# A change to a kernel

A Trainium2 kernel in Tile. Each change is traced through the code before it is run; then its result is given, and at the end why.

## The inputs

From the reference program:

~~~python
D_MODEL = 2048
BATCH = 1
SEQ = 256
DEPTH = 2
N_A_LAYERS = DEPTH // 2
N_B_LAYERS = DEPTH - N_A_LAYERS
CHUNK = 128
A_WIDTH = D_MODEL
A_GROUPS = 8
A_GROUP_DIM = A_WIDTH // A_GROUPS
HEAD_DIM = 64
N_Q_HEADS = D_MODEL // HEAD_DIM
N_KV_HEADS = 4
Q_PER_KV = N_Q_HEADS // N_KV_HEADS
WINDOW = 128
ROPE_THETA = 10000.0
D_FF = 4 * D_MODEL
LN_EPS = 1e-5
DEEPNORM_ALPHA = (2.0 * DEPTH) ** 0.25
DEEPNORM_BETA = (8.0 * DEPTH) ** -0.25
kernel_name = "yoco_sgu_swa_sink_deepnorm_trunk"
_drawn_inputs = setup_inputs
def setup_inputs(seed: int = 0) -> dict:
    key = jax.random.key(seed)
    ks = jax.random.split(key, 20)
    f32 = jnp.float32
    def nrm(k, shape, scale):
        return jax.random.normal(k, shape, f32) * scale
    x = jax.random.normal(ks[0], (BATCH, SEQ, D_MODEL), f32)
    a_w_in = nrm(ks[1], (N_A_LAYERS, D_MODEL, 2 * A_WIDTH), D_MODEL ** -0.5)
    a_b_in = nrm(ks[2], (N_A_LAYERS, 2 * A_WIDTH), 0.02)
    a_ln_v_g = 1.0 + nrm(ks[3], (N_A_LAYERS, A_WIDTH), 0.02)
    a_ln_v_b = nrm(ks[4], (N_A_LAYERS, A_WIDTH), 0.02)
    a_w_s = nrm(ks[5], (N_A_LAYERS, A_GROUPS, CHUNK, CHUNK), CHUNK ** -0.5)
    a_b_s = 1.0 + nrm(ks[6], (N_A_LAYERS, A_GROUPS, CHUNK), 0.1)
    a_w_out = nrm(ks[7], (N_A_LAYERS, A_WIDTH, D_MODEL), DEEPNORM_BETA * A_WIDTH ** -0.5)
    w_k = nrm(ks[8], (D_MODEL, N_KV_HEADS * HEAD_DIM), D_MODEL ** -0.5)
    w_v = nrm(ks[9], (D_MODEL, N_KV_HEADS * HEAD_DIM), DEEPNORM_BETA * D_MODEL ** -0.5)
    kv_w = jnp.concatenate([w_k, w_v], axis=-1)
    kv_b = nrm(ks[10], (2 * N_KV_HEADS * HEAD_DIM,), 0.02)
    b_w_q = nrm(ks[11], (N_B_LAYERS, D_MODEL, N_Q_HEADS * HEAD_DIM), D_MODEL ** -0.5)
    b_b_q = nrm(ks[12], (N_B_LAYERS, N_Q_HEADS * HEAD_DIM), 0.02)
    b_sinks = nrm(ks[13], (N_B_LAYERS, N_Q_HEADS), 1.0)
    b_w_o = nrm(ks[14], (N_B_LAYERS, N_Q_HEADS * HEAD_DIM, D_MODEL),
                DEEPNORM_BETA * (N_Q_HEADS * HEAD_DIM) ** -0.5)
    mlp_w_up = nrm(ks[15], (DEPTH, D_MODEL, D_FF), DEEPNORM_BETA * D_MODEL ** -0.5)
    mlp_w_down = nrm(ks[16], (DEPTH, D_FF, D_MODEL), DEEPNORM_BETA * D_FF ** -0.5)
    ln_g = 1.0 + nrm(ks[17], (DEPTH, 2, D_MODEL), 0.02)
    ln_b = nrm(ks[18], (DEPTH, 2, D_MODEL), 0.02)
    return {"x": x, "a_w_in": a_w_in, "a_b_in": a_b_in, "a_ln_v_g": a_ln_v_g,
            "a_ln_v_b": a_ln_v_b, "a_w_s": a_w_s, "a_b_s": a_b_s, "a_w_out": a_w_out,
            "kv_w": kv_w, "kv_b": kv_b, "b_w_q": b_w_q, "b_b_q": b_b_q,
            "b_sinks": b_sinks, "b_w_o": b_w_o, "mlp_w_up": mlp_w_up,
            "mlp_w_down": mlp_w_down, "ln_g": ln_g, "ln_b": ln_b}
def setup_inputs(seed=0):
    import zlib
    import numpy as np
    out = dict(_drawn_inputs(seed))
    spreads = {}
    factors = {'a_b_in': 8.0,
     'a_ln_v_g': 31.234,
     'a_ln_v_b': 31.882,
     'kv_b': 7.821,
     'b_b_q': 64.0,
     'b_sinks': 8.0,
     'a_b_s': 3.63,
     'b_w_q': 2.919}
    for name, (base, spread) in spreads.items():
        noise = np.random.default_rng([zlib.crc32(name.encode()), seed]).standard_normal(out[name].shape)
        drawn = base * np.exp(spread * noise) if base else spread * noise
        out[name] = __import__('jax').numpy.asarray(drawn.astype(out[name].dtype))
    for name, factor in factors.items():
        out[name] = (out[name] * factor).astype(out[name].dtype)
    return out
~~~

## The kernel

This version passes the check below. Parts that the changes do not touch are left out, as marked.

~~~python
from contextlib import ExitStack
from functools import partial
import numpy as np
import concourse.bass as bass
import concourse.tile as tile
from concourse import mybir
from concourse._compat import with_exitstack
from concourse.masks import make_identity
F32 = mybir.dt.float32
F32R = mybir.dt.float32r
AF = mybir.ActivationFunctionType
ALU = mybir.AluOpType
AX = mybir.AxisListType
P = 128
S = 256
NT = S // P
D = 2048
NK = D // P
DFF = 4 * D
CHUNKS = ((1024, 1),) * 7 + ((1024, 0),)
HD = 64
NQH = D // HD
NKV = 4
QPK = NQH // NKV
NG = 8
ALPHA = 4.0 ** 0.25
EPS = 1e-5
NEG = -3.0e38
TILE = 1024
RAW = 4
SLOTS = 5
EXTRA_SLOTS = 4
STATIONARY = (0, 7, 5, 4, 6, 2, 3)
HELD = (0, 2, 3, 4)
SCORES = (3, 5, 7)
FLIPS = (7, 9, 11)
VALUES = (9, 11, 13)
TAIL_LEAD = 6
TAIL_TURNS = (11, 12, 13, 13)
HEAD_LEAD = 8
HEAD_TURNS = (5, 7, 7, 8)
KV_TURNS = (4, 5, 6, 7)
def down_steps(groups, rounds):
    plain = [("plain", (n, i)) for n in range(2 * rounds, 4) for i in range(2 * groups)]
    if not rounds:
        return plain
    steps = []
    for part in (range(4), range(4, 7)):
        steps += [("strassen", (g, o)) for g in range(groups) for o in part]
    every = -(-len(steps) // len(plain))
    out = []
    for i, step in enumerate(steps):
        out.append(step)
        if (i + 1) % every == 0 and plain:
            out.append(plain.pop(0))
    return out + plain
class Weights:
    def __init__(self, tc, pool, wide, tiles, homes, operands):
        self.tc, self.nc, self.pool, self.wide = tc, tc.nc, pool, wide
        self.tiles, self.homes, self.operands = tiles, homes, operands
        self.others = []
        self.later = []
        self.borrowed, self.borrowed_from = [], 0
        self.raw, self.parts, self.held = {}, {}, []
        self.n_raw = self.n_split = self.n_used = 0
        self.free = {"w": SLOTS, "extra": 0}
        self.free_raw = RAW
        self.pairs = []
        self.extra, self.extra_end = None, 0
        self.in_order = False
    def lend(self, pool, end):
        self.extra, self.extra_end = pool, end
        self.free["extra"] = EXTRA_SLOTS
    def borrow(self, tile, first):
        self.borrowed, self.borrowed_from = [(tile[:, i, 0], tile[:, i, 1]) for i in range(4)], first
    def _place(self, n):
        if n >= self.borrowed_from and self.borrowed:
            return "borrowed", *self.borrowed.pop(0)
        for kind, pool, bufs in (("extra", self.extra, EXTRA_SLOTS), ("w", self.pool, SLOTS)):
            left = self.extra_end - n
            if self.free[kind] and (0 < left <= EXTRA_SLOTS or left > 2 * EXTRA_SLOTS
                                    if kind == "extra" else not 0 < left <= EXTRA_SLOTS):
                self.free[kind] -= 1
                return kind, *(pool.tile([P, TILE], F32R, tag=f"w_{part}", bufs=bufs, name=f"w_{part}")
                               for part in ("hi", "lo"))
        return None
    def ahead(self, n_split=None):
        nc = self.nc
        n_split = len(self.operands) if n_split is None else n_split
        while self.n_split < min(n_split, len(self.operands)):
            place = self._place(self.n_split)
            if place is None:
                break
            kind, hi, lo = place
# ... lines 95 to 109 left out
            self.n_split += 1
    def end(self, n):
        self.raw.pop(n)
        if self.homes[n] == "w":
            self.free_raw += 1
            return
        for pair in self.pairs:
            if n in pair[1]:
                pair[2].append(n)
        self.pairs = [pair for pair in self.pairs if len(pair[2]) < 2]
    def pieces(self, n):
        return [slice(0, TILE // 2), slice(TILE // 2, TILE)] if n == 0 else [slice(0, TILE)]
    def load(self, n):
        while self.n_raw < min(n, len(self.tiles)):
            if self.homes[self.n_raw] == "w":
# ... lines 125 to 127 left out
                raw = self.pool.tile([P, TILE], F32, tag="w_raw", bufs=RAW, name="w_raw")
            else:
                if not self.pairs or len(self.pairs[-1][1]) == 2:
                    if len(self.pairs) == 2:
                        break
                    self.pairs.append((self.wide.tile([P, 2, TILE], F32, tag="wide", name="w_wide"),
                                       [], []))
                pair, began, _ = self.pairs[-1]
                raw = pair[:, len(began)]
                began.append(self.n_raw)
            for s in self.pieces(self.n_raw):
                self.dma(raw[:, s], self.tiles[self.n_raw][:, s])
            self.raw[self.n_raw] = raw
            self.n_raw += 1
            if self.others:
                self.dma(*self.others.pop(0))
    def dma(self, out, in_):
        self.tc.keep_in_program_order(self.nc.sync.dma_start(out=out, in_=in_))
    def get(self, ahead=None):
        n = self.n_used
        self.n_used += 1
        self.ahead(None if ahead is None else n + 1 + ahead)
        self.load(len(self.tiles))
        for stages in self.later:
            stages.pop(0)()
        self.later[:] = [stages for stages in self.later if stages]
        hi, lo, kind = self.parts.pop(n)
        self.held.append(kind)
        return hi, lo
    def release(self):
        kind = self.held.pop(0)
        if kind != "borrowed":
            self.free[kind] += 1
@with_exitstack
def trunk(ctx: ExitStack, tc: tile.TileContext, t, out):
    nc = tc.nc
    const = ctx.enter_context(tc.tile_pool(name="const", bufs=1))
    wpool = ctx.enter_context(tc.tile_pool(name="wpool", bufs=1))
    big = ctx.enter_context(tc.tile_pool(name="big", bufs=1))
    bc = ctx.enter_context(tc.tile_pool(name="bc", bufs=2))
    work = ctx.enter_context(tc.tile_pool(name="work", bufs=2))
    small = ctx.enter_context(tc.tile_pool(name="small", bufs=2))
    psum = ctx.enter_context(tc.tile_pool(name="psum", bufs=2, space=bass.MemoryType.PSUM))
    tiles, homes, operands = [], [], []
    ends = {}
    def add_tiles(new):
        for w in new:
            tiles.append(w)
            homes.append("w")
            operands.append((len(tiles) - 1, None, (len(tiles) - 1,)))
    def add_down(width, rounds, down):
        groups = width // 512
        at = {}
        for kind, i in down_steps(groups, rounds):
            if kind == "plain":
                add_tiles([down.pop(0)])
                continue
            g, o = i
            for name in {0: ("B11",), 1: ("B22", "B12"), 5: ("B21",)}.get(o, ()):
                at[g, name] = len(tiles)
                tiles.append(down.pop(0))
                homes.append("wide" if name in ("B11", "B12") else "w")
            b11, b12, b22, b21 = (at.get((g, name)) for name in ("B11", "B12", "B22", "B21"))
            operands.append([(b11, None, ()),
                             (b22, (b11, b12), ()),
                             (b11, (b12, b22), ()),
                             (b12, (b11, b22), (b12, b22)),
                             (b11, None, ()),
                             (b21, (b11, b21), (b21,)),
                             (b11, None, (b11,))][o])
    def tiles_of(name):
        w = t[name]
        return [w[i] for i in range(w.shape[0])]
    for name in ("win_v", "win_u", "wout", "mlp0", "kv", "wq", "wo", "mlp1"):
        if name.startswith("mlp"):
            up, down = tiles_of("up" + name[3:]), tiles_of("down" + name[3:])
            for width, rounds in CHUNKS:
                n_up = width * D // (P * TILE)
                add_tiles(up[:n_up])
                del up[:n_up]
                add_down(width, rounds, down)
        else:
            some = tiles_of(name)
            if name == "wo":
                some = some[0:6] + some[8:14] + some[6:8] + some[14:]
            add_tiles(some)
        ends[name] = len(operands)
    weights = Weights(tc, wpool, bc, tiles, homes, operands)
    ident = const.tile([P, P], F32, name="ident")
    make_identity(nc, ident)
    half = const.tile([P, 1], F32, name="half")
    nc.gpsimd.memset(half, -0.5)
    warm = const.tile([P, 1], F32, name="warm")
    nc.scalar.activation(out=warm, in_=half, func=AF.Gelu)
    zeros = work.tile([P, 512], F32, tag="part", name="zeros")
    nc.vector.memset(zeros, 0.0)
    for n in range(2):
        ps = psum.tile([P, 512], F32, tag="aux", name="ps_w")
        nc.tensor.matmul(out=ps, lhsT=zeros[:, 0:P], rhs=zeros, start=True, stop=True)
    def load_wide(name):
        c = bc.tile([P, D], F32, tag="wide", name=f"b_{name}")
        for s in (slice(0, D // 2), slice(D // 2, D)):
            weights.others.append((c[:, s], t[name][:, s].partition_broadcast(P)))
        return c
    def high(dst_hi, src):
        nc.scalar.copy(out=dst_hi, in_=src)
    def low(dst_lo, src, dst_hi):
        nc.vector.tensor_tensor(out=dst_lo, in0=src, in1=dst_hi.bitcast(F32), op=ALU.subtract)
    def split(dst_hi, dst_lo, src):
        high(dst_hi, src)
        low(dst_lo, src, dst_hi)
    def by_halves(x):
        return lambda k, part, tok: x[:, k, part * S + tok * P:part * S + (tok + 1) * P]
    def by_pairs(x):
        return lambda k, part, tok: x[:, k // 2, part, k % 2 * NT + tok, :]
    def row_steps(stat, apart=None, nk=NK):
        if apart:
            ps = [psum.tile([P, 512], F32, tag=apart, name="ps_r") for tok in range(NT)]
        else:
            both = psum.tile([P, NT, 512], F32, tag="mm", name="ps_r")
            ps = [both[:, tok, :] for tok in range(NT)]
        def step(i, tok, hi, lo):
            for j in range(2):
                k = 2 * i + j
                wh, wl = hi[:, j * 512:(j + 1) * 512], lo[:, j * 512:(j + 1) * 512]
                xh, xl = (stat(k, part, tok) for part in range(2))
                first, last = k == 0, k == nk - 1
                nc.tensor.matmul(out=ps[tok], lhsT=xh, rhs=wh, start=first, stop=False)
                nc.tensor.matmul(out=ps[tok], lhsT=xh, rhs=wl, start=False, stop=False)
                nc.tensor.matmul(out=ps[tok], lhsT=xl, rhs=wh, start=False, stop=last)
        return ps, [partial(step, i) for i in range(nk // 2)]
    def rows_product(stat, nk=NK):
        ps, steps = row_steps(stat, nk=nk)
        for i, step in enumerate(steps):
            hi, lo = weights.get()
            for tok in range(NT):
                step(tok, hi, lo)
            weights.release()
        return ps
    def col_steps(stat, merged=None):
        if merged is None:
            ps = psum.tile([P, 2, 2 * S], F32, tag="mm", name="ps_c")
# ... lines 270 to 291 left out
                    def low():
                        if tok != 0:
                            nc.tensor.matmul(out=ps[:, b, 0:S], lhsT=lo[:, w], rhs=stat[:, k, 0:S],
                                             start=False, stop=False)
                    for half in ((low, high) if last else (high, low)):
                        half()
        return ps, [partial(step, i) for i in range(NK // 4)]
    def cols_product(stat, fillers=None, merged=None):
        ps, steps = col_steps(stat, merged)
        for i, step in enumerate(steps):
            hi, lo = weights.get()
            step(None, hi, lo)
            weights.release()
            if fillers is not None:
                fillers()
        return ps
    turns = []
    def skewed(steps, lead, done=None, turn_at=()):
        held = []
        for i in range(len(steps) + lead):
# ... lines 312 to 325 left out
    def gather_halves(ps, bias=None):
        part = work.tile([P, 2, S], F32, tag="part", name="part")
        if bias is None:
            nc.scalar.copy(out=part, in_=ps[:, :, S:])
        else:
            for b in range(2):
                nc.scalar.activation(out=part[:, b, :], in_=ps[:, b, S:], func=AF.Identity,
                                     bias=bias[:, b:b + 1])
        full = work.tile([P, 2, S], F32, tag="full", name="full")
        nc.vector.tensor_tensor(out=full, in0=ps[:, :, 0:S], in1=part, op=ALU.add)
        return full
    def stats_tile():
        return small.tile([P, NT, 4, 6], F32, tag="stats", name="stats")
    def moments(stats, tok):
        mv = small.tile([P, 2], F32, tag="mv", bufs=4, name="mv")
        nc.vector.bn_aggr(out=mv, in_=stats[:, tok])
        ve = small.tile([P, 1], F32, tag="ve", bufs=4, name="ve")
        nc.vector.tensor_scalar(out=ve, in0=mv[:, 1:2], scalar1=EPS, scalar2=None, op0=ALU.add)
        rstd = small.tile([P, 1], F32, tag="rstd", bufs=4, name="rstd")
        nc.gpsimd.tensor_tensor(out=rstd, in0=ve, in1=half, op=ALU.pow)
        return mv[:, 0:1], rstd
    def norm_rows(acc, stats, g, b, tok, done):
        mu, rstd = moments(stats, tok)
        for q in range(4):
            s = slice(q * 512, (q + 1) * 512)
            a = acc[:, tok, s]
            nc.vector.scalar_tensor_tensor(out=a, in0=a, scalar=mu, in1=g[:, s],
                                           op0=ALU.subtract, op1=ALU.mult)
            nc.vector.scalar_tensor_tensor(out=a, in0=a, scalar=rstd, in1=b[:, s],
                                           op0=ALU.mult, op1=ALU.add)
            done(q)
    def norm_transposed(acc, stats, g, b, xT, tok):
        def turn(q):
            pt = psum.tile([P, 4, P], F32, tag="aux", name="pt")
            for k in range(4):
                kk = slice((4 * q + k) * P, (4 * q + k + 1) * P)
                nc.tensor.transpose(out=pt[:, k, :], in_=acc[:, tok, kk], identity=ident)
            kk = slice(4 * q, 4 * q + 4)
            split(xT[:, kk, tok * P:(tok + 1) * P], xT[:, kk, S + tok * P:S + (tok + 1) * P], pt)
        norm_rows(acc, stats, g, b, tok, lambda q: turns.append(partial(turn, q)))
    def residual(acc, ps, n, stats, scale, toks=range(NT)):
        s = slice(n * 512, (n + 1) * 512)
        for tok in toks:
            nc.vector.scalar_tensor_tensor(out=acc[:, tok, s], in0=acc[:, tok, s], scalar=scale,
                                           in1=ps[tok], op0=ALU.mult, op1=ALU.add)
            if stats is not None:
                nc.vector.bn_stats(out=stats[:, tok, n, :], in_=acc[:, tok, s])
    def last_rows(x, stat, stats, scale, norm, norm_turns=True, ns=(3,), nk=NK):
        ps, steps = {}, []
        for n in ns:
            ps[n], some = row_steps(by_halves(stat), "mm" if n == 3 else "aux", nk)
            steps += some
        def done(i, tok):
            n = ns[i // (nk // 2)]
            if (i + 1) % (nk // 2):
                return
            weights.in_order = weights.in_order or n == ns[-1]
            residual(x, ps[n], n, stats, scale, [tok])
            if n == ns[-1]:
                norm(tok)
        skewed(steps, TAIL_LEAD, done, TAIL_TURNS if norm_turns else ())
    def borrow(tag, first):
        if first < len(operands):
            weights.borrow(big.tile([P, 4, 2, TILE], F32R, tag=tag, name="lent"), first)
    def strassen_steps(hT, groups, n, held, first, scale):
        own = {1: (0, 1, ALU.subtract), 5: (0, 0, ALU.add), 6: (1, 0, ALU.add)}
        banks = {}
        def evict(o, bank):
            if o in own:
                tok, c, op = own[o]
                a = x[:, tok, (n + c) * 512:(n + c + 1) * 512]
                nc.vector.scalar_tensor_tensor(out=a, in0=a, scalar=scale, in1=bank,
                                               op0=ALU.mult, op1=op)
            elif first:
                nc.scalar.copy(out=held[:, HELD.index(o), :], in_=bank)
            else:
                a = held[:, HELD.index(o), :]
                nc.vector.tensor_tensor(out=a, in0=bank, in1=a, op=ALU.add)
            if o == 6 and scale != 1.0:
                a = x[:, 1, (n + 1) * 512:(n + 2) * 512]
                nc.scalar.mul(out=a, in_=a, mul=scale)
        def step(g, o):
            if o not in banks:
                two = psum.tile([P, 2, 512], F32, tag="aux", name="ps_s")
                banks[o], banks[o + 1] = two[:, 0, :], two[:, 1, :]
            hi, lo = weights.get()
            for j in range(2):
                k = 2 * g + j
                wh, wl = hi[:, j * 512:(j + 1) * 512], lo[:, j * 512:(j + 1) * 512]
                xh, xl = (hT[:, k, part, STATIONARY[o], :] for part in range(2))
                start, stop = k == 0, k == 2 * groups - 1
                nc.tensor.matmul(out=banks[o], lhsT=xh, rhs=wh, start=start, stop=False)
                nc.tensor.matmul(out=banks[o], lhsT=xh, rhs=wl, start=False, stop=False)
                nc.tensor.matmul(out=banks[o], lhsT=xl, rhs=wh, start=False, stop=stop)
            weights.release()
            if g == groups - 1:
                evict(o, banks[o])
        return step
    def strassen_end(n, held):
        m1, m5, m7, m6 = (held[:, i, :] for i in range(4))
        (x11, x12), (x21, x22) = ([x[:, tok, (n + c) * 512:(n + c + 1) * 512] for c in range(2)]
                                  for tok in range(NT))
        for out, a, b, op in ((m6, m6, m1, ALU.subtract), (x11, x11, m1, ALU.add),
                              (x21, x21, m6, ALU.subtract), (x21, x21, m7, ALU.add),
                              (m5, m6, m5, ALU.subtract), (x12, x12, m5, ALU.add),
                              (x22, x22, m5, ALU.add), (x22, x22, m7, ALU.subtract)):
            yield partial(nc.vector.tensor_tensor, out=out, in0=a, in1=b, op=op)
    def mlp(x, xT, extra, norm, loads, tags, end):
        stats = stats_tile()
        x_tag, h_tag = tags
        held, ends = None, []
        for fc, (width, rounds) in enumerate(CHUNKS):
            last = fc == len(CHUNKS) - 1
            def act(c, ps):
                part = work.tile([P, 2, S], F32, tag="part", name="part")
                nc.scalar.copy(out=part, in_=ps[:, :, S:])
                full = work.tile([P, 2, S], F32, tag="full", name="full")
                def gather():
                    nc.vector.tensor_tensor(out=full, in0=ps[:, :, 0:S], in1=part, op=ALU.add)
                    if not rounds:
                        nc.vector.scalar_tensor_tensor(out=full, in0=full, scalar=0.0, in1=full,
                                                       op0=ALU.max, op1=ALU.mult)
                if not rounds:
                    hi, lo = (hT[:, 2 * c:2 * c + 2, i * S:(i + 1) * S] for i in range(2))
                    weights.later.append([gather, partial(high, hi, full), partial(low, lo, full, hi)])
                    return
                a = full.rearrange("p b (t q) -> p (b t) q", t=NT)
                his, los = ([hT[:, c, i, h:h + 4] for h in (0, 4)] for i in range(2))
                sums = []
                def square():
                    nc.scalar.activation(out=full, in_=full, func=AF.Relu)
                    nc.scalar.activation(out=full, in_=full, func=AF.Square)
                def add():
                    b = work.tile([P, 4, P], F32, tag="part", name="sums")
                    nc.vector.tensor_tensor(out=b[:, 0:2], in0=a[:, 0:4:3],
                                            in1=a[:, 1:2].to_broadcast([P, 2, P]), op=ALU.subtract)
                    nc.vector.tensor_tensor(out=b[:, 2], in0=a[:, 0], in1=b[:, 1], op=ALU.add)
                    nc.vector.tensor_tensor(out=b[:, 3], in0=b[:, 2], in1=a[:, 2], op=ALU.subtract)
                    high(his[0], a)
                    sums.append(b)
                def both():
                    high(his[1], sums[0])
                    low(los[0], a, his[0])
                    low(los[1], sums[0], his[1])
                weights.later.append([gather, square, add, both])
            c0 = 0
            if last:
                loads()
            if fc == 0:
                c0 = HEAD_LEAD // 4
                heads = [col_steps(xT) for _ in range(c0)]
                skewed([f for _, steps in heads for f in steps], HEAD_LEAD, turn_at=HEAD_TURNS)
            shape = [P, width // 256, 2, 8, P] if rounds else [P, NK, 2 * S]
            hT = big.tile(shape, F32R, tag=h_tag, name="hT")
            stat = by_pairs(hT) if rounds else by_halves(hT)
            scale = ALPHA if fc == 0 else 1.0
            with tc.manual_schedule(engines={mybir.EngineType.DVE, mybir.EngineType.Activation}):
                if fc == 0:
                    for c in range(c0):
                        act(c, heads[c][0])
                for c in range(c0, width // 256):
                    act(c, cols_product(xT))
                    for _ in range(-(-len(ends) // (width // 256 - c))):
                        ends.pop(0)()
                    if c == 2:
                        weights.in_order = False
                if last:
                    borrow(x_tag, end)
                strassen, rows = None, {}
                if rounds:
                    first = held is None
                    if first:
                        held = extra.tile([P, 4, 512], F32, name="held")
                    strassen = strassen_steps(hT, width // 512, 0, held, first, scale)
                for kind, i in down_steps(width // 512, rounds):
                    if kind == "strassen":
                        strassen(*i)
                        continue
                    n, i = i
                    if n >= 2 and last:
                        break
                    if n not in rows:
                        rows[n] = row_steps(stat, nk=width // P)
                    hi, lo = weights.get()
                    for tok in range(NT):
                        rows[n][1][i](tok, hi, lo)
                    weights.release()
                    if i == width // 256 - 1:
                        residual(x, rows[n][0], n, stats if last else None, scale)
                if rounds and not any(r for _, r in CHUNKS[fc + 1:]):
                    ends += strassen_end(0, held)
            if last:
                last_rows(x, hT, stats, scale, partial(norm, stats, hT), end < len(operands), (2, 3),
                          width // P)
    cos = const.tile([P, S], F32, name="cos")
    sin = const.tile([P, S], F32, name="sin")
    bk = const.tile([P, 2], F32, name="bk")
    bq = const.tile([P, NK], F32, name="bq")
    sink = const.tile([P, NQH], F32, name="sink")
    mask = const.tile([P, 2 * P], F32, name="mask")
# ... lines 526 to 530 left out
    x = big.tile([P, NT, D], F32, tag="xa", name="x")
    xT = big.tile([P, NK, 2 * S], F32R, tag="A", name="xT")
    with tc.tile_pool(name="gating", bufs=1) as gp:
        raw = gp.tile([P, NK, S], F32, tag="uT", name="raw")
        for q in range(8):
            for k in ([slice(0, 1), slice(1, 2)] if q == 0 else [slice(2 * q, 2 * q + 2)]):
                weights.dma(raw[:, k, :], t["xT"][:, k, :])
                if k.start == 0:
                    weights.load(1)
                split(xT[:, k, 0:S], xT[:, k, S:], raw[:, k, :])
            weights.ahead(q + 1)
            weights.load(q + 2)
        bv = gp.tile([P, NK, S], F32, tag="uT", name="bv").rearrange("p k s -> p (k s)")
        for n in range(4):
            s = slice(n * 512, (n + 1) * 512)
            weights.others.append((bv[:, s], t["b_in_v"][:, s].partition_broadcast(P)))
        bs = gp.tile([P, NG * P], F32, name="bs")
        wsT = gp.tile([P, NG, P], F32, name="wsT")
        lnv_g = bc.tile([P, D], F32, tag="wide", name="lnv_g")
        lnv_b = bc.tile([P, D], F32, tag="wide", name="lnv_b")
        bu = gp.tile([P, NK], F32, name="bu")
        weights.others.append((wsT, t["w_sT"]))
        for w, name in ((lnv_g, "lnv_g"), (lnv_b, "lnv_b")):
            for s in (slice(0, D // 2), slice(D // 2, D)):
                weights.others.append((w[:, s], t[name][:, s].partition_broadcast(P)))
        weights.others.append((bu, t["b_in_u"]))
        weights.others.append((bs, t["b_s"].partition_broadcast(P)))
        for b in range(NT):
            for s in (slice(0, D // 2), slice(D // 2, D)):
                weights.others.append((x[:, b, s], t["x"][b * P:(b + 1) * P, s]))
        weights.others += [(cos, t["cos"]), (sin, t["sin"]), (bk, t["b_k"]), (bq, t["b_q"]),
                           (sink, t["sinks"].partition_broadcast(P))]
        v = gp.tile([P, NT, D], F32, name="v")
        vstats = stats_tile()
        for n in range(4):
# ... lines 566 to 570 left out
            for tok in range(NT):
                tmp = work.tile([P, 512], F32, tag="part", name="tmp")
# ... lines 573 to 575 left out
        def norm_v():
            for tok in range(NT):
                mu, rstd = moments(vstats, tok)
                for q in range(4):
                    s = slice(q * 512, (q + 1) * 512)
                    nc.vector.scalar_tensor_tensor(out=v[:, tok, s], in0=v[:, tok, s], scalar=mu,
                                                   in1=lnv_g[:, s], op0=ALU.subtract, op1=ALU.mult)
                    nc.vector.scalar_tensor_tensor(out=v[:, tok, s], in0=v[:, tok, s], scalar=rstd,
                                                   in1=lnv_b[:, s], op0=ALU.mult, op1=ALU.add)
        uT = gp.tile([P, NK, S], F32, tag="uT", name="uT")
        yT = big.tile([P, NK, 2 * S], F32R, tag="B", name="yT")
        def gate(g):
            ps = psum.tile([P, 2, NT, P], F32, tag="aux", name="ps_g")
            for b in range(2):
                for c in range(NT):
                    d = (2 * g + b) * P
                    nc.tensor.matmul(out=ps[:, b, c, :], lhsT=v[:, c, d:d + P], rhs=wsT[:, g, :],
                                     start=True, stop=True)
            sg = work.tile([P, 2 * NT, P], F32, tag="part", name="sg")
            nc.vector.tensor_tensor(
                out=sg, in0=ps.rearrange("p b c i -> p (b c) i"),
                in1=bs[:, g * P:(g + 1) * P].unsqueeze(1).to_broadcast([P, 2 * NT, P]), op=ALU.add)
            y = work.tile([P, 2, S], F32, tag="full", name="y")
            nc.vector.tensor_tensor(out=y, in0=sg.rearrange("p (b c) i -> p b (c i)", b=2),
                                    in1=uT[:, 2 * g:2 * g + 2, :], op=ALU.mult)
            split(yT[:, 2 * g:2 * g + 2, 0:S], yT[:, 2 * g:2 * g + 2, S:], y)
        for c in range(NK // 2):
            ps = cols_product(xT)
            full = gather_halves(ps)
            for b in range(2):
                kk = 2 * c + b
                nc.scalar.activation(out=uT[:, kk, :], in_=full[:, b, :], func=AF.Gelu,
                                     bias=bu[:, kk:kk + 1])
            if c == 0:
# ... lines 610 to 613 left out
        gate(7)
    stats = stats_tile()
    g0, b0 = load_wide("ln_g00"), load_wide("ln_b00")
    with tc.tile_pool(name="extra0", bufs=1) as extra:
        weights.lend(extra, ends["mlp0"])
        borrow("A", ends["wout"])
        for n in range(3):
            residual(x, rows_product(by_halves(yT)), n, stats, ALPHA)
        last_rows(x, yT, stats, ALPHA, lambda tok: norm_transposed(x, stats, g0, b0, yT, tok))
        kept = []
        def norm(stats, hT, tok):
            kept[2:] = [hT]
            norm_transposed(x, stats, *kept, tok)
        mlp(x, yT, extra, norm, lambda: kept.extend((load_wide("ln_g01"), load_wide("ln_b01"))),
            ("B", "A"), ends["mlp0"])
        xT = kept[2]
    with tc.tile_pool(name="attn", bufs=2) as attn:
        def rope(full, scale):
            swap = attn.tile([P, 2, S], F32, tag="swap", bufs=1, name="swap")
            for q in range(4):
                src, dst = slice((q ^ 1) * 32, (q ^ 1) * 32 + 32), slice(q * 32, q * 32 + 32)
                if q % 2:
                    nc.vector.tensor_copy(out=swap[dst], in_=full[src])
                else:
                    nc.scalar.copy(out=swap[dst], in_=full[src])
            both = [P, 2, S]
            turned = attn.tile([P, 2, S], F32, tag="turned", bufs=1, name="turned")
            nc.vector.scalar_tensor_tensor(out=turned, in0=full, scalar=scale,
                                           in1=cos.unsqueeze(1).to_broadcast(both),
                                           op0=ALU.mult, op1=ALU.mult)
            nc.vector.tensor_tensor(out=swap, in0=swap, in1=sin.unsqueeze(1).to_broadcast(both),
                                    op=ALU.mult)
            nc.vector.scalar_tensor_tensor(out=turned, in0=swap, scalar=scale, in1=turned,
                                           op0=ALU.mult, op1=ALU.add)
            return turned
        psk, steps = col_steps(xT)
        psv = psum.tile([P, NT, 512], F32, tag="mm", name="ps_v")
        bvv = work.tile([P, 512], F32, tag="part", name="bvv")[:, 0:NKV * HD]
        nc.scalar.dma_start(out=bvv, in_=t["b_v"].partition_broadcast(P))
        def v_step(i, tok, hi, lo):
            for j in range(4):
                k = 4 * i + j
                wh, wl = hi[:, j * 256:(j + 1) * 256], lo[:, j * 256:(j + 1) * 256]
                o = psv[:, tok, 0:256]
                xh = xT[:, k, tok * P:(tok + 1) * P]
                xl = xT[:, k, S + tok * P:S + (tok + 1) * P]
                first, last = k == 0, k == NK - 1
                nc.tensor.matmul(out=o, lhsT=xh, rhs=wh, start=first, stop=False)
                nc.tensor.matmul(out=o, lhsT=xh, rhs=wl, start=False, stop=False)
                nc.tensor.matmul(out=o, lhsT=xl, rhs=wh, start=False, stop=last)
        skewed(steps + [partial(v_step, i) for i in range(NK // 4)], HEAD_LEAD, turn_at=KV_TURNS)
        weights.in_order = False
        kr = rope(gather_halves(psk, bk), 1.0)
        kT = attn.tile([P, 2, NKV, S], F32R, bufs=1, name="kT")
# ... lines 668 to 675 left out
        vv = work.tile([P, NT, NKV, HD], F32, tag="full", name="vv")
        nc.vector.tensor_tensor(out=vv.rearrange("p n g d -> p n (g d)"), in0=psv[:, :, 0:256],
                                in1=bvv.unsqueeze(1).to_broadcast([P, NT, NKV * HD]), op=ALU.add)
        vp = attn.tile([P, NT, NKV, 5, HD], F32R, bufs=1, name="vp")
# ... lines 680 to 683 left out
        nsink = small.tile([P, NQH], F32, bufs=1, name="nsink")
        nc.vector.tensor_scalar(out=nsink, in0=sink, scalar1=-1.0, scalar2=None, op0=ALU.mult)
        oT = big.tile([P, NK, 2 * S], F32R, tag="B", name="oT")
        def attention(g, qT):
            units = [(0, 0, 8, 1), (1, 0, 4, 2), (1, 4, 4, 2)]
            st = {}
            def scores(u):
                n, h0, nh, nb = units[u]
                sc = psum.tile([P, 1024], F32, tag="aux", name="sc")
# ... lines 693 to 699 left out
                p = attn.tile([P, nh, w], F32, tag="p", bufs=3, name="p")
# ... lines 701 to 705 left out
                top = small.tile([P, nh], F32, tag="top", bufs=3, name="top")
# ... lines 707 to 710 left out
                es = small.tile([P, nh], F32, tag="es", bufs=3, name="es")
                nc.vector.tensor_tensor(out=es.rearrange("p (r j) -> p r j", r=2), in0=sk, in1=top2,
                                        op=ALU.add)
                den = small.tile([P, nh], F32, tag="den", bufs=3, name="den")
# ... lines 715 to 718 left out
                rinv = small.tile([P, nh], F32, tag="rinv", bufs=3, name="rinv")
# ... lines 720 to 724 left out
            def flip(u):
                n, h0, nh, nb = units[u]
                p = st["p", u]
                ps = psum.tile([P, 8, P], F32, tag="aux", name="ps_p")
                for i in range(nh):
                    for b in range(nb):
                        nc.tensor.transpose(out=ps[:, i * nb + b, :], in_=p[:, i, b * P:(b + 1) * P],
                                            identity=ident)
                pT = bc.tile([P, 2, 8, P], F32R, tag="wide", name="pT")
                split(pT[:, 0], pT[:, 1], ps)
                st["pT", u] = pT
            def values(u):
# ... lines 737 to 739 left out
                ps = psum.tile([P, 512], F32, tag="aux", name="ps_o")[:, 0:w]
# ... lines 741 to 752 left out
        steps = []
        slot = 0
        def do_steps():
            nonlocal slot
            slot += 1
            for at, step in sorted((s for s in steps if s[0] <= slot), key=lambda s: s[0]):
                step()
            steps[:] = [s for s in steps if s[0] > slot]
        for g in range(NKV):
            qT = attn.tile([P, QPK, S], F32R, tag="qT", bufs=1, name="qT")
            for c in range(2):
                psq = psum.tile([P, 512], F32, tag="mm", name="ps_q")
                ps = cols_product(xT, do_steps, merged=psq)
                q = work.tile([P, 2, S], F32, tag="full", name="q")
                for b in range(2):
# ... lines 768 to 777 left out
            for these in attention(g, qT):
                steps += [(slot + at, step) for at, step in these.items()]
        stats = stats_tile()
        both = [row_steps(by_halves(oT)) for _ in range(2)]
        for n, tiles in ((0, range(6)), (1, range(6)), (0, range(6, 8)), (1, range(6, 8))):
            for i in tiles:
# ... lines 784 to 788 left out
    for n in range(2):
        residual(x, both[n][0], n, stats, ALPHA)
    g0, b0 = load_wide("ln_g10"), load_wide("ln_b10")
    extra = ctx.enter_context(tc.tile_pool(name="extra1", bufs=1))
    weights.lend(extra, ends["mlp1"])
    borrow("A", ends["wo"])
    residual(x, rows_product(by_halves(oT)), 2, stats, ALPHA)
    last_rows(x, oT, stats, ALPHA, lambda tok: norm_transposed(x, stats, g0, b0, oT, tok))
    wide = []
    def norm_out(stats, hT, tok):
        def store(q):
            s = slice(q * 512, (q + 1) * 512)
            nc.sync.dma_start(out=out[tok * P:(tok + 1) * P, s], in_=x[:, tok, s])
        norm_rows(x, stats, *wide, tok, store)
    mlp(x, oT, extra, norm_out, lambda: wide.extend((load_wide("ln_g11"), load_wide("ln_b11"))),
        ("B", "A"), ends["mlp1"])
def row_tiles(w):
    k, n = w.shape
    return w.reshape(k // 256, 2, P, n // 512, 512).transpose(3, 0, 2, 1, 4).reshape(-1, P, TILE)
def col_tiles(w):
    k, n = w.shape
    return w.reshape(k // 512, 4, P, n // 256, 256).transpose(3, 0, 2, 1, 4).reshape(-1, P, TILE)
def down_tiles(w):
    out, at = [], 0
    for width, rounds in CHUNKS:
        c = w[at:at + width].reshape(-1, P, 4, 512)
        at += width
        for kind, i in down_steps(width // 512, rounds):
            if kind == "plain":
                n, k = i
                out.append(c[2 * k:2 * k + 2, :, n])
                continue
            g, o = i
            for r, n in {0: ((0, 0),), 1: ((1, 1), (0, 1)), 5: ((1, 0),)}.get(o, ()):
                out.append(c[4 * g + r:4 * g + 4:2, :, n])
    return np.stack(out).transpose(0, 2, 1, 3).reshape(-1, P, TILE)
def by_partition(v):
    return v.reshape(-1, P).T
def tables():
    f32 = np.float32
    freq = f32(10000.0) ** (-np.arange(0, HD, 2, dtype=f32) / f32(HD))
    ang = np.arange(S, dtype=f32)[:, None] * freq[None, :]
    cos, sin = np.cos(ang).T, np.sin(ang).T
    return np.concatenate([cos] * 4).astype(f32), np.concatenate([-sin, sin] * 2).astype(f32)
def layout(i):
    a = {k: np.asarray(v) for k, v in i.items()}
    x = a["x"][0]
    d = {"x": x, "xT": x.reshape(S, NK, P).transpose(2, 1, 0)}
    d["win_v"], d["win_u"] = row_tiles(a["a_w_in"][0][:, D:]), col_tiles(a["a_w_in"][0][:, :D])
    d["wout"] = row_tiles(a["a_w_out"][0])
    kv, kb = a["kv_w"], NKV * HD
    d["kv"] = np.concatenate([col_tiles(kv[:, :kb]), col_tiles(kv[:, kb:])])
    d["wq"], d["wo"] = col_tiles(a["b_w_q"][0]), row_tiles(a["b_w_o"][0])
    for l in range(2):
        d[f"up{l}"] = col_tiles(a["mlp_w_up"][l])
        d[f"down{l}"] = down_tiles(a["mlp_w_down"][l])
    d["b_in_v"], d["b_in_u"] = a["a_b_in"][:, D:], by_partition(a["a_b_in"][0, :D])
    d["lnv_g"], d["lnv_b"] = a["a_ln_v_g"], a["a_ln_v_b"]
    d["b_s"] = a["a_b_s"].reshape(1, NG * P)
    d["w_sT"] = a["a_w_s"][0].transpose(2, 0, 1)
    g, b = a["ln_g"], a["ln_b"]
    for l in range(2):
# ... lines 851 to 857 left out
def kernel(**inputs):
    import concourse.bacc as bacc
    from concourse.bass_utils import run_bass_kernel_spmd
    arrays = layout(inputs)
    nc = bacc.Bacc("TRN2", target_bir_lowering=False, num_devices=1)
    t = {k: nc.dram_tensor(f"in_{k}", v.shape, mybir.dt.from_np(v.dtype), kind="ExternalInput").ap()
         for k, v in arrays.items()}
    out = nc.dram_tensor("out", (S, D), F32, kind="ExternalOutput").ap()
    with tile.TileContext(nc) as tc:
        trunk(tc, t, out)
    r = run_bass_kernel_spmd(nc, [{f"in_{k}": v for k, v in arrays.items()}], core_ids=[0])
    return r.results[0]["out"].reshape(1, S, D)
~~~

## The check

Each version is built for the chip and then run in the instruction-level simulator with its race detector on. The run must end, and the outputs must be finite and agree with the reference within bounds. A version can fail by a data race, a semaphore race, a deadlock, NaN or inf, wrong values, a read of memory that it has not written, or a refusal by the build. The simulator fills memory that was never written with NaN and refuses most reads of bytes that still belong to an earlier tile. Tile gives a tile its slot at its first write; tiles of one tag take their slots in the order in which the code first writes them, while other ready work may be reordered; a deadlock over slots is found when the kernel is built.

## Change 1, to the kernel above

~~~diff
--- before.py
+++ after.py
@@ -17,7 +17,7 @@
 D = 2048
 NK = D // P
 DFF = 4 * D
-CHUNKS = ((1024, 1),) * 7 + ((1024, 0),)
+CHUNKS = ((1024, 1),) * 7 + ((1024, 0),), ((1024, 1),) * 8
 HD = 64
 NQH = D // HD
 NKV = 4
@@ -40,13 +40,15 @@
 HEAD_LEAD = 8
 HEAD_TURNS = (5, 7, 7, 8)
 KV_TURNS = (4, 5, 6, 7)
-def down_steps(groups, rounds):
+def down_steps(groups, rounds, last):
     plain = [("plain", (n, i)) for n in range(2 * rounds, 4) for i in range(2 * groups)]
     if not rounds:
         return plain
     steps = []
     for part in (range(4), range(4, 7)):
         steps += [("strassen", (g, o)) for g in range(groups) for o in part]
+    if last:
+        return steps + plain
     every = -(-len(steps) // len(plain))
     out = []
     for i, step in enumerate(steps):
@@ -175,10 +177,10 @@
             tiles.append(w)
             homes.append("w")
             operands.append((len(tiles) - 1, None, (len(tiles) - 1,)))
-    def add_down(width, rounds, down):
+    def add_down(width, rounds, last, down):
         groups = width // 512
         at = {}
-        for kind, i in down_steps(groups, rounds):
+        for kind, i in down_steps(groups, rounds, last):
             if kind == "plain":
                 add_tiles([down.pop(0)])
                 continue
@@ -201,11 +203,11 @@
     for name in ("win_v", "win_u", "wout", "mlp0", "kv", "wq", "wo", "mlp1"):
         if name.startswith("mlp"):
             up, down = tiles_of("up" + name[3:]), tiles_of("down" + name[3:])
-            for width, rounds in CHUNKS:
+            for width, rounds in CHUNKS[int(name[3:])]:
                 n_up = width * D // (P * TILE)
                 add_tiles(up[:n_up])
                 del up[:n_up]
-                add_down(width, rounds, down)
+                add_down(width, rounds, not up, down)
         else:
             some = tiles_of(name)
             if name == "wo":
@@ -370,13 +372,18 @@
                                            in1=ps[tok], op0=ALU.mult, op1=ALU.add)
             if stats is not None:
                 nc.vector.bn_stats(out=stats[:, tok, n, :], in_=acc[:, tok, s])
-    def last_rows(x, stat, stats, scale, norm, norm_turns=True, ns=(3,), nk=NK):
+    def last_rows(x, stat, stats, scale, norm, norm_turns=True, ns=(3,), nk=NK, between=()):
         ps, steps = {}, []
+        between = list(between)
         for n in ns:
-            ps[n], some = row_steps(by_halves(stat), "mm" if n == 3 else "aux", nk)
+            ps[n], some = row_steps(stat, "mm" if n == 3 else "aux", nk)
             steps += some
         def done(i, tok):
             n = ns[i // (nk // 2)]
+            if tok == 0 and i >= 2:
+                for f in between[:2]:
+                    f()
+                del between[:2]
             if (i + 1) % (nk // 2):
                 return
             weights.in_order = weights.in_order or n == ns[-1]
@@ -421,7 +428,7 @@
             if g == groups - 1:
                 evict(o, banks[o])
         return step
-    def strassen_end(n, held):
+    def strassen_end(n, held, stats):
         m1, m5, m7, m6 = (held[:, i, :] for i in range(4))
         (x11, x12), (x21, x22) = ([x[:, tok, (n + c) * 512:(n + c + 1) * 512] for c in range(2)]
                                   for tok in range(NT))
@@ -430,12 +437,16 @@
                               (m5, m6, m5, ALU.subtract), (x12, x12, m5, ALU.add),
                               (x22, x22, m5, ALU.add), (x22, x22, m7, ALU.subtract)):
             yield partial(nc.vector.tensor_tensor, out=out, in0=a, in1=b, op=op)
-    def mlp(x, xT, extra, norm, loads, tags, end):
+            for full, (tok, c), end in ((x11, (0, 0), m1), (x12, (0, 1), m5), (x21, (1, 0), m7),
+                                        (x22, (1, 1), m7)):
+                if stats is not None and out is full and b is end:
+                    yield partial(nc.vector.bn_stats, out=stats[:, tok, n + c, :], in_=out)
+    def mlp(x, xT, extra, norm, loads, tags, end, chunks):
         stats = stats_tile()
         x_tag, h_tag = tags
         held, ends = None, []
-        for fc, (width, rounds) in enumerate(CHUNKS):
-            last = fc == len(CHUNKS) - 1
+        for fc, (width, rounds) in enumerate(chunks):
+            last = fc == len(chunks) - 1
             def act(c, ps):
                 part = work.tile([P, 2, S], F32, tag="part", name="part")
                 nc.scalar.copy(out=part, in_=ps[:, :, S:])
@@ -469,7 +480,7 @@
                     low(los[1], sums[0], his[1])
                 weights.later.append([gather, square, add, both])
             c0 = 0
-            if last:
+            if last and not rounds:
                 loads()
             if fc == 0:
                 c0 = HEAD_LEAD // 4
@@ -497,7 +508,7 @@
                     if first:
                         held = extra.tile([P, 4, 512], F32, name="held")
                     strassen = strassen_steps(hT, width // 512, 0, held, first, scale)
-                for kind, i in down_steps(width // 512, rounds):
+                for kind, i in down_steps(width // 512, rounds, last):
                     if kind == "strassen":
                         strassen(*i)
                         continue
@@ -512,11 +523,12 @@
                     weights.release()
                     if i == width // 256 - 1:
                         residual(x, rows[n][0], n, stats if last else None, scale)
-                if rounds and not any(r for _, r in CHUNKS[fc + 1:]):
-                    ends += strassen_end(0, held)
+                if rounds and not any(r for _, r in chunks[fc + 1:]):
+                    ends += strassen_end(0, held, stats if last else None)
             if last:
-                last_rows(x, hT, stats, scale, partial(norm, stats, hT), end < len(operands), (2, 3),
-                          width // P)
+                late = [loads, lambda: [weights.dma(*d) for d in weights.others]] if rounds else []
+                last_rows(x, stat, stats, scale, partial(norm, stats, hT), end < len(operands), (2, 3),
+                          width // P, late + ends)
     cos = const.tile([P, S], F32, name="cos")
     sin = const.tile([P, S], F32, name="sin")
     bk = const.tile([P, 2], F32, name="bk")
@@ -619,13 +631,14 @@
         borrow("A", ends["wout"])
         for n in range(3):
             residual(x, rows_product(by_halves(yT)), n, stats, ALPHA)
-        last_rows(x, yT, stats, ALPHA, lambda tok: norm_transposed(x, stats, g0, b0, yT, tok))
+        last_rows(x, by_halves(yT), stats, ALPHA,
+                  lambda tok: norm_transposed(x, stats, g0, b0, yT, tok))
         kept = []
         def norm(stats, hT, tok):
             kept[2:] = [hT]
             norm_transposed(x, stats, *kept, tok)
         mlp(x, yT, extra, norm, lambda: kept.extend((load_wide("ln_g01"), load_wide("ln_b01"))),
-            ("B", "A"), ends["mlp0"])
+            ("B", "A"), ends["mlp0"], CHUNKS[0])
         xT = kept[2]
     with tc.tile_pool(name="attn", bufs=2) as attn:
         def rope(full, scale):
@@ -793,7 +806,8 @@
     weights.lend(extra, ends["mlp1"])
     borrow("A", ends["wo"])
     residual(x, rows_product(by_halves(oT)), 2, stats, ALPHA)
-    last_rows(x, oT, stats, ALPHA, lambda tok: norm_transposed(x, stats, g0, b0, oT, tok))
+    last_rows(x, by_halves(oT), stats, ALPHA,
+              lambda tok: norm_transposed(x, stats, g0, b0, oT, tok))
     wide = []
     def norm_out(stats, hT, tok):
         def store(q):
@@ -801,19 +815,19 @@
             nc.sync.dma_start(out=out[tok * P:(tok + 1) * P, s], in_=x[:, tok, s])
         norm_rows(x, stats, *wide, tok, store)
     mlp(x, oT, extra, norm_out, lambda: wide.extend((load_wide("ln_g11"), load_wide("ln_b11"))),
-        ("B", "A"), ends["mlp1"])
+        ("B", "A"), ends["mlp1"], CHUNKS[1])
 def row_tiles(w):
     k, n = w.shape
     return w.reshape(k // 256, 2, P, n // 512, 512).transpose(3, 0, 2, 1, 4).reshape(-1, P, TILE)
 def col_tiles(w):
     k, n = w.shape
     return w.reshape(k // 512, 4, P, n // 256, 256).transpose(3, 0, 2, 1, 4).reshape(-1, P, TILE)
-def down_tiles(w):
+def down_tiles(w, chunks):
     out, at = [], 0
-    for width, rounds in CHUNKS:
+    for width, rounds in chunks:
         c = w[at:at + width].reshape(-1, P, 4, 512)
         at += width
-        for kind, i in down_steps(width // 512, rounds):
+        for kind, i in down_steps(width // 512, rounds, at == len(w)):
             if kind == "plain":
                 n, k = i
                 out.append(c[2 * k:2 * k + 2, :, n])
@@ -841,7 +855,7 @@
     d["wq"], d["wo"] = col_tiles(a["b_w_q"][0]), row_tiles(a["b_w_o"][0])
     for l in range(2):
         d[f"up{l}"] = col_tiles(a["mlp_w_up"][l])
-        d[f"down{l}"] = down_tiles(a["mlp_w_down"][l])
+        d[f"down{l}"] = down_tiles(a["mlp_w_down"][l], CHUNKS[l])
     d["b_in_v"], d["b_in_u"] = a["a_b_in"][:, D:], by_partition(a["a_b_in"][0, :D])
     d["lnv_g"], d["lnv_b"] = a["a_ln_v_g"], a["a_ln_v_b"]
     d["b_s"] = a["a_b_s"].reshape(1, NG * P)
~~~

### Trace

1. Diff, in order.
- `CHUNKS`: becomes a pair of 8-chunk tuples; the second layer's last chunk goes from `(1024, 0)` to `(1024, 1)`.
- `down_steps`: new `last`, which puts all strassen steps before the plain ones.
- `add_down` and the trunk loop: pass `not up`; touches `tiles`, `homes`, `operands`.
- `last_rows`: takes a `stat` function and a `between` list, popped two at a time in `done`.
- `strassen_end`: takes `stats` and yields `bn_stats` into `stats[:, tok, n + c, :]`.
- `mlp`: takes `chunks`; `loads()` moves into `late` when the last chunk has rounds; `late + ends` goes to `last_rows`.
- Callers pass `by_halves(yT)`, `by_halves(oT)`, `CHUNKS[0]`, `CHUNKS[1]`; `down_tiles` takes `chunks`.

2. Parsing of `CHUNKS = ((1024, 1),) * 7 + ((1024, 0),), ((1024, 1),) * 8`. The comma binds last, so `CHUNKS[0]` and `CHUNKS[1]` have 8 entries each. Both uses index by layer.

3. Do host tiles and kernel operands agree? `n_up` is 1024*2048/(128*1024) = 16 and 128 up tiles exist, so `not up` is true exactly at the eighth chunk. In `down_tiles`, `at` is 8192 = `len(w)` at the eighth chunk. Both call `down_steps(2, 1, True)` there: 14 strassen steps, then 8 plain ones, with `B11`, `B22`, `B12`, `B21` popped in the same order. In `mlp`, `last` is also true only at fc = 7. They agree.

4. Is the stationary view of the last chunk right? `hT` has shape `[P, 4, 2, 8, P]` when rounds is 1, and `stat` is `by_pairs(hT)`, giving `x[:, k // 2, part, k % 2 * NT + tok, :]`. With `nk=width // P` = 8, k // 2 is 0 to 3. `a` packs (b t), which matches `k % 2 * NT + tok`. The old `by_halves` callers now pass it explicitly. Closed.

5. The last chunk of the second layer: fourteen `strassen(*i)` calls run, then the first plain step has n = 2 and `if n >= 2 and last: break` fires. The remaining 8 operands, n = 2 then n = 3, are those which `last_rows` consumes in that order. PSUM: strassen takes "aux" pairs for o = 0, 2, 4, 6 over two slots; the n = 2 rows take two "aux" slots after the evictions and n = 3 takes two "mm" slots. Each slot is 2 banks, 8 in all.

6. `strassen_end` by hand, with `stats` given. The identity tests compare the same unpacked objects. The yield sequence is: m6 -= m1; x11 += m1; bn(x11); x21 -= m6; x21 += m7; bn(x21); m5 = m6 - m5; x12 += m5; bn(x12); x22 += m5; x22 -= m7; bn(x22). That is 8 arithmetic items and 4 statistics, 12 items. The columns are `stats[:, 0, 0]`, `[:, 1, 0]`, `[:, 0, 1]`, `[:, 1, 1]`, each taken after its block's final update.

7. First layer: at fc = 6 the test `not any(r for _, r in chunks[fc + 1:])` holds and last is False, so 8 items go into `ends`. At fc = 7 the c loop drains ceil(8/4) = 2, then 2, 2, 2. `between` is then empty, and n = 0, 1 get statistics through `residual` with `stats if last`. Closed.

8. Second layer: nothing enters `ends` until fc = 7, after that chunk's c loop. So all 12 go to `last_rows`, and `late` adds 2 (`loads` and the DMA flush). `between` has 14 items. Are all of them popped?
`done` pops at `if tok == 0 and i >= 2:`, two per call. `ns=(2, 3)` with nk // 2 = 4 gives 8 steps, i = 0 to 7. The body of `skewed` is left out, but i = 8 would make `ns[i // 4]` an index error, and a repeated (i, 0) at i = 3 or 7 would repeat `residual`. The index of the done step is thus the step's own.

9. Pops by trip, with tok = 0:
- i = 2: loads, flush.
- i = 3: m6, x11.
- i = 4: bn(x11), x21 -= m6.
- i = 5: x21 += m7, bn(x21).
- i = 6: m5, x12.
- i = 7: bn(x12), x22 += m5.
Six calls take 12 items. Two remain: `x22 -= m7` and bn(x22). Does a later line run them? After `skewed`, `last_rows` ends; `between = list(between)` is a local copy, and no printed line after it in `mlp` calls `ends`. Calls with tok = 1 do not pop. The two are never issued.

10. What is read then? `norm_out` for tok 1 calls `norm_rows`, which calls `moments`: `nc.vector.bn_aggr(out=mv, in_=stats[:, tok])` reads all four groups of `stats[:, 1]`. Groups 2 and 3 come from `residual`, group 0 from bn(x21). Group 1 has as only writer the dropped bn(x22), since no plain step with n = 1 exists when rounds is 1. So 6 floats per partition are read unwritten.

11. What do those bytes hold? Tag "stats" has two slots, and the printed tiles are `vstats`, the first layer's, mlp0's, the second layer's and mlp1's: five. The slot has earlier owners whose bytes are still there, so the read is of another tile's data, or of bytes this tile never wrote.

12. Remaining places. `load_wide` at i = 2 takes "wide" slots after the strassen pairs; the flush issues their DMAs before `norm`, so g and b are written before their read. The flush does not clear `weights.others`; a repeat would only rewrite the same values. `borrow(x_tag, end)` does nothing, since `end` equals `len(operands)`.
`bn_stats` on 512 columns of SBUF is the form `residual` uses, on the same engine. The Trainium skill's VectorE page says program order alone does not make a read after write safe there; Tile supplies those semaphores. No second failure.

13. Weighing. The missing bn(x22) is certain on every schedule, being a count: 14 items against 12 pops. The missing `x22 -= m7` would also give wrong values in rows 128 to 255, columns 512 to 1023, but the unwritten statistics are met first, at `bn_aggr` for tok 1, before any output of that token. The forecast is a read of memory not written by its tile.

Verdict before the run: it reads memory that it has not written, or goes out of bounds (chance of passing: 3 in 100).

### Result

The version read memory that it had not written, or went out of bounds.

~~~text
RuntimeError: Attempt to read data for sbuf tensor stats_11116 (id: 1656) accessed memory that's potentially conflicting with
  - stats_2360 (line 340, id: 387)
~~~

## Trying a fix

Steps 9 and 10 found this fault. `stats_11116` (id 1656) is likely mlp1's tile, read by `bn_aggr` for tok 1; `stats_2360` (line 340, id 387) is an earlier tile in its slot. The repair must issue the two leftover items before tok 1's norm.

~~~diff
--- before.py
+++ after.py
@@ -381,5 +381,5 @@
         def done(i, tok):
             n = ns[i // (nk // 2)]
-            if tok == 0 and i >= 2:
+            if tok == 0 and i >= 2 or i == len(ns) * (nk // 2) - 1:
                 for f in between[:2]:
                     f()
~~~

The call for i = 7, tok 1 becomes a seventh pop, so 14 places meet 14 items. It issues `x22 -= m7` and bn(x22) ahead of `norm(1)`; `norm(0)` needs nothing later than bn(x12), popped at i = 7, tok 0. Other callers have an empty list. No tile is added. The remaining risk is a fault beyond this read, such as the repeated `weights.others` DMAs or the bounds, which the first run never reached. Chance of passing: 88 in 100.

The patched version passed the check.

The run confirms that issuing the last two callables at i = 7, tok 1 ends the refused read, with outputs within bounds; the patched version was not run on a chip. The patch cures the fault and gives up no part of the change. The run does not show whether `weights.others` DMAs are repeated. The same count stays tied to two pops per call, so a longer list would need more pops, for instance a final call that empties it.

## Why change 1 failed

The deciding rule is that most reads of bytes still belonging to an earlier tile are refused, this `bn_aggr`'s among them; it comes from the stated check. That the write is missing comes from the printed code, given one call of `done` per index and token; the body of `skewed`, which makes those calls, is left out.

Before the change the last chunk had rounds 0. Its c loop drained `ends` with a rounded-up share per trip, and `residual` wrote the statistics of n = 0 and 1, so neither could be lost. A chip would be harmed too, by the code: stale statistics would enter the mean and `rstd`, and x22 would lack a subtraction (not run).

The trace in hindsight. The forecast was right. Steps 8 and 9 decided it, and they hold. Two statements are loose: step 2 speaks of two uses of `CHUNKS` where the diff prints four, all indexed by layer, and step 3's `down_steps(2, 1, True)` holds for the second layer only, since the first layer's eighth chunk has rounds 0. Step 8 reasons about the left-out body of `skewed`; its index argument forbids i = 8 and a repeated residual, though not a repeated call at another index, and the results fit one call per index. Step 11's earlier owner is confirmed as a "stats" tile, though not which of those written before mlp1's. Step 13's second fault, the lost `x22 -= m7`, has the same cause; the patched version issues it.

To carry over. When a change defers a list of operations to be popped a fixed number per step, count the items for each configuration against the pops times the steps that qualify, and name the reader of whatever is left over.
